# A change to a kernel

A Trainium2 kernel in raw Bass. Each change is traced through the code before it is run; then its result is given, and at the end why.

## The inputs

From the reference program:

~~~python
D_MODEL = 1024
BATCH = 1
SEQ = 1024
DEPTH = 2
DEC_BATCH = 1
DEC_SEQ = 32
PAST_LEN = 1024
CHUNK = 64
QBLOCK = 128
D_MIX = D_MODEL
M_HEADS = 8
M_DK = 64
M_DV = 64
M_WIDTH = M_HEADS * M_DV
A_HEADS = 8
NOPE_DIM = 64
ROPE_DIM = 32
V_DIM = 64
A_WIDTH = A_HEADS * V_DIM
Q_RANK = 256
KV_RANK = 256
ROPE_THETA = 10000.0
D_FF = -(-8 * D_MODEL // (3 * 256)) * 256
RMS_EPS = 1e-6
F_BIAS_INIT = 3.0
ATTN_SCALE = (NOPE_DIM + ROPE_DIM) ** -0.5
IN_SIZES = (M_HEADS * M_DK, M_HEADS * M_DK, M_WIDTH, M_WIDTH, 2 * M_HEADS, Q_RANK, KV_RANK, ROPE_DIM)
D_IN = 2 * M_HEADS * M_DK + 2 * M_WIDTH + 2 * M_HEADS + Q_RANK + KV_RANK + ROPE_DIM
kernel_name = "hymba_mlstm_mla_streaming_step"
_drawn_inputs = setup_inputs
def setup_inputs(seed: int = 0) -> dict:
    key = jax.random.key(seed)
    ks = jax.random.split(key, 24)
    f32 = jnp.float32
    def nrm(k, shape, scale):
        return jax.random.normal(k, shape, f32) * scale
    def gain(k, shape):
        return 1.0 + 0.05 * jax.random.normal(k, shape, f32)
    b_gates = jnp.concatenate([nrm(ks[8], (DEPTH, M_HEADS), 0.1),
                               F_BIAS_INIT + nrm(ks[9], (DEPTH, M_HEADS), 0.5)], axis=-1)
    return {
        "x_prompt": nrm(ks[0], (BATCH, SEQ, D_MODEL), 1.0),
        "x_sample": nrm(ks[1], (DEC_BATCH, DEC_SEQ, D_MODEL), 1.0),
        "cache_ckv": nrm(ks[2], (DEPTH, DEC_BATCH, PAST_LEN, KV_RANK), 1.0),
        "cache_krope": nrm(ks[3], (DEPTH, DEC_BATCH, PAST_LEN, ROPE_DIM), 1.0),
        "state_mlstm_C": nrm(ks[4], (DEPTH, DEC_BATCH, M_HEADS, M_DK, M_DV), 0.5),
        "state_mlstm_n": nrm(ks[5], (DEPTH, DEC_BATCH, M_HEADS, M_DK), 0.5),
        "state_mlstm_m": nrm(ks[6], (DEPTH, DEC_BATCH, M_HEADS), 1.0),
        "g_pre_mix": gain(ks[10], (DEPTH, D_MODEL)),
        "g_post_mix": gain(ks[11], (DEPTH, D_MODEL)),
        "g_pre_ffn": gain(ks[12], (DEPTH, D_MODEL)),
        "g_post_ffn": gain(ks[13], (DEPTH, D_MODEL)),
        "w_in": nrm(ks[7], (DEPTH, D_MODEL, D_IN), D_MODEL ** -0.5),
        "b_gates": b_gates,
        "g_mlstm_head": gain(ks[14], (DEPTH, M_WIDTH)),
        "g_q_norm": gain(ks[15], (DEPTH, Q_RANK)),
        "w_uq": nrm(ks[16], (DEPTH, Q_RANK, A_HEADS * (NOPE_DIM + ROPE_DIM)), Q_RANK ** -0.5),
        "g_kv_norm": gain(ks[17], (DEPTH, KV_RANK)),
        "w_ukv": nrm(ks[18], (DEPTH, KV_RANK, A_HEADS * (NOPE_DIM + V_DIM)), KV_RANK ** -0.5),
        "w_out": nrm(ks[19], (DEPTH, D_MIX, D_MODEL), D_MIX ** -0.5),
        "w_ffn_in": nrm(ks[20], (DEPTH, D_MODEL, 2 * D_FF), D_MODEL ** -0.5),
        "w_ffn_out": nrm(ks[21], (DEPTH, D_FF, D_MODEL), D_FF ** -0.5),
    }
def setup_inputs(seed=0):
    import zlib
    import numpy as np
    out = dict(_drawn_inputs(seed))
    spreads = {}
    factors = {'g_q_norm': 4.183}
    for name, (base, spread) in spreads.items():
        noise = np.random.default_rng([zlib.crc32(name.encode()), seed]).standard_normal(out[name].shape)
        drawn = base * np.exp(spread * noise) if base else spread * noise
        out[name] = jnp.asarray(drawn.astype(out[name].dtype))
    for name, factor in factors.items():
        out[name] = (out[name] * factor).astype(out[name].dtype)
    return out
~~~

## The kernel

This version passes the check below. Parts that the changes do not touch are left out, as marked.

~~~python
from contextlib import ExitStack
import concourse.bass as bass
from concourse import mybir
F32 = mybir.dt.float32
F32R = mybir.dt.float32r
ALU = mybir.AluOpType
ACT = mybir.ActivationFunctionType
AX = mybir.AxisListType.X
P = 128
D = 1024
KT = D // P
SEQ, DEC, PAST = 1024, 32, 1024
T = SEQ + DEC
# ... lines 14 to 16 left out
HEADS, HD = 8, 64
PAIRS = HEADS // 2
# ... lines 19 to 23 left out
CH = 9
TP = CH * P
CG = 3
KEYS = T + PAST
HB = HD + 1
SLAB = 1024
BANK = 512
# ... lines 31 to 55 left out
def encoder_step(nc, a, o):
    with ExitStack() as ctx:
        base = -(-nc.sbuf_base // 32) * 32
        room = (nc.sbuf_usable_end - base) // 32 * 32
        ctx.enter_context(nc.sbuf_tensor("arena", [P, room // 4], F32))
        place = [0]
        def home(name, col, cols, dt=F32, rows=P):
            return nc.alloc_sbuf_tensor_at(name, [rows, cols], dt, offset=base + 4 * col)
# ... lines 64 to 68 left out
        def sem(name):
            return ctx.enter_context(nc.semaphore(name))
        X = sb("residual", KT * T)
        Y = sb("branch", KT * T)
# ... lines 73 to 77 left out
        W2 = sb("work", 2 * T)
# ... lines 79 to 83 left out
        UROW = sb("b_minus_m", TP, rows=8)
        TRIG = home("trig", UCOL, T)[64:128, :]
        IDN = sb("identity", P)
        ONES = sb("ones", P)
        CM = sb("causal", P)
# ... lines 89 to 93 left out
        BG = sb("gate_bias", LAYERS * 3, rows=8)
        SEL = sb("pair_select", PAIRS * P, rows=8)
        DEC_ALL = sb("decay_by_pair", PAIRS * CH)
# ... lines 97 to 100 left out
        PS = ctx.enter_context(nc.psum_tensor("acc", [P, 8 * BANK], F32))
        x_spill = nc.dram_tensor("x_spill", [P, KT * T], F32, kind="Internal").ap()
        def bank(b, w, rows=(0, P), off=0):
            return PS[rows[0]:rows[1], b * BANK + off:b * BANK + off + w]
        def pset(s, rows=(0, P)):
            return PS[rows[0]:rows[1], 3 * s * BANK:3 * (s + 1) * BANK].rearrange("p (n c) -> p n c", n=3)[:, :, 0:TG]
        def by(ap, n):
            return ap.rearrange("p (n c) -> p n c", n=n)
# ... lines 109 to 114 left out
        def yt(k):
            return Y[:, k * T:(k + 1) * T]
        QT, KTT, VT, OM = X[:, 0:TP], X[:, TP:2 * TP], X[:, 2 * TP:3 * TP], X[:, 3 * TP:3 * TP + T]
        KW = X[:, 4 * TP:5 * TP]
        VX = X[:, 5 * TP:5 * TP + CH * 2 * HB]
        C0 = 5 * TP + CH * 2 * HB
        CS = X[:, C0:C0 + 11 * 2 * HB]
        def cs(c, rows=(0, P), cols=(0, 2 * HB)):
            return X[rows[0]:rows[1], C0 + c * 2 * HB + cols[0]:C0 + c * 2 * HB + cols[1]]
        def gt(i, c0=0, c1=TP):
            return Y[0:8, i * TP + c0:i * TP + c1]
        G4 = 5 * TP
        QTS = (QT, Y[:, 4 * T:4 * T + TP])
        KTS = (KTT, Y[:, 4 * T + TP:4 * T + 2 * TP])
        OMS = (OM, RS)
        PTG = (W2[:, 0:6 * P], Y[:, 4 * T + 2 * TP:4 * T + 2 * TP + 6 * P])
        WT = W2[:, 6 * P:12 * P]
# ... lines 132 to 138 stand in the diff
        HEAD0, HEAD1 = STAGE + 8 * T, STAGE + 8 * T + 4 * SEQ
        QH = [home(f"q_hi{i}", c, SEQ, F32R) for i, c in enumerate((HEAD0, HEAD1))]
        QL = [home(f"q_lo{i}", c + SEQ, SEQ, F32R) for i, c in enumerate((HEAD0, HEAD1))]
        KH = [home(f"k_hi{i}", c + 2 * SEQ, SEQ, F32R) for i, c in enumerate((HEAD0, HEAD1))]
        KL = [home(f"k_lo{i}", c + 3 * SEQ, SEQ, F32R) for i, c in enumerate((HEAD0, HEAD1))]
        NAT, QA = home("latent_rows", HEAD1, CH * 288), home("sample_absorbed", HEAD1 + CH * 288, 512)
        OCH, OCL = home("sample_latent_hi", HEAD1 + CH * 288, 512, F32R), home("sample_latent_lo", HEAD1 + CH * 288 + 512, 512, F32R)
        CKN = home("cache_krope_rows", HEAD1 + 4 * SEQ, 256)
# ... lines 147 to 152 stand in the diff
        KRF = Y[64:96, 6 * T:6 * T + KEYS]
        KRRAW = 7 * T
        VN = X[:, 0:8 * 768]
        QF = X[0:96, 6144:6144 + SEQ]
        KF = X[0:64, 7168:7168 + SEQ], W2[0:64, T:T + SEQ]
        WUKT = W2[0:64, 0:2048]
        PR = [SS[:, 0:BANK], SS[:, BANK:2 * BANK], RS[:, 0:BANK], RS[:, BANK:2 * BANK]]
# ... lines 160 to 169 left out
        sq_ready, sq_added = sem("sq_ready"), sem("sq_added")
        csq_ready, csq_added = sem("csq_ready"), sem("csq_added")
        ms_ready, rs_ready = sem("ms_ready"), sem("rs_ready")
        scaled, hi_ready, h_ready, h_ready_pool = sem("scaled"), sem("hi_ready"), sem("h_ready"), sem("h_ready_pool")
        f_ready, softplus_ready, args_ready = sem("f_ready"), sem("softplus_ready"), sem("args_ready")
        gate_exps, gate_turned, gates_ready = sem("gate_exps"), sem("gate_turned"), sem("gates_ready")
        m_stored = sem("m_stored")
# ... lines 177 to 183 stand in the diff
        cache_loaded, rows_known = sem("cache_loaded"), sem("rows_known")
        lat_scaled, lat_hi, lat_ready = sem("lat_scaled"), sem("lat_hi"), sem("lat_ready")
        cache_turned, cache_taken, new_taken = sem("cache_turned"), sem("cache_taken"), sem("new_taken")
        kr_mul, kr_turned, kr_full = sem("kr_mul"), sem("kr_turned"), sem("kr_full")
        krope_hi, rows_set = sem("krope_hi"), sem("rows_set")
        nat_turned, nat_staged, nat_stored = sem("nat_turned"), sem("nat_staged"), sem("nat_stored")
# ... lines 190 to 264 left out
        def _(pool):
# ... lines 266 to 268 left out
            def split(l, slot, use, landed, count, to=None, to_use=None):
# ... lines 270 to 276 left out
                pool.tensor_tensor(lo, raw, hi, ALU.subtract).then_inc(slab_ready[to], 1)
# ... lines 278 to 280 left out
            def before_norm(l, i):
# ... lines 282 to 287 left out
                for k in LO_POOL:
                    pool.wait_ge(hi_ready, (l * 2 + i) * KT + k + 1)
                    pool.tensor_tensor(HL[:, k * T:(k + 1) * T], yt(k), HH[:, k * T:(k + 1) * T], ALU.subtract).then_inc(h_ready_pool, 1)
            with pool.Fori(0, LAYERS) as l:
# ... lines 292 to 302 left out
                pool.tensor_tensor(W2[64:128, T:2 * T], Y[64:128, KRRAW:KRRAW + T], TRIG, ALU.mult).then_inc(kr_mul, 1)
# ... lines 304 to 331 left out
                def lo_parts(h):
                    hd = l * HEADS + h
                    pool.wait_ge(qhi_ready, hd + 1)
                    pool.tensor_tensor(QL[h % 2][0:96], QF, QH[h % 2][0:96], ALU.subtract).then_inc(q_split, 1)
                    pool.drain()
                    pool.wait_ge(khi_ready, hd + 1)
                    pool.tensor_tensor(KL[h % 2][0:64], KF[h % 2], KH[h % 2][0:64], ALU.subtract).then_inc(k_split, 1)
# ... lines 339 to 346 left out
                pool.tensor_tensor(VN.rearrange("p (j c) -> p j c", c=192)[:, :, 64:128], one32, one32, ALU.mult).then_inc(v_ones, 1)
# ... lines 348 to 369 left out
        def _(pe):
# ... lines 371 to 412 left out
            for c in range(CH):
# ... lines 414 to 417 left out
                for k in range(KT):
                    src = Y[:, c * D + k * P:c * D + (k + 1) * P] if c < CH - 1 else W2[0:DEC, k * P:(k + 1) * P]
                    mm = pe.transpose(bank(2 * (c % 4), w, off=k * P), src, IDN[0:w, 0:w])
                mm.then_inc(in_turned, 1)
            pe.wait_ge(in_taken, CH)
            with pe.Fori(0, LAYERS) as l:
# ... lines 424 to 434 left out
                def mlstm(p, par):
                    u = l * PAIRS + p
# ... lines 437 to 439 left out
                    last = slice((CH - 1) * P, CH * P)
                    for c in range(CH - 1):
                        pe.transpose(PS[:, 3 * BANK + c * P:3 * BANK + (c + 1) * P], VT[:, c * P:(c + 1) * P], IDN[:, :])
                    pe.transpose(bank(7, P), VT[:, last], IDN[:, :])
                    pe.transpose(bank(7, P, off=P), KTS[par][:, last], IDN[:, :]).then_inc(kv_turned, 1)
                    for c in range(CH - 1):
                        mm = pe.transpose(PS[:, 5 * BANK + c * P:5 * BANK + (c + 1) * P], KTS[par][:, c * P:(c + 1) * P], IDN[:, :])
                    mm.then_inc(kv_turned, 1)
                    fill(p + 1, 0, 3)
                    pe.wait_ge(vx_ready, u + 1)
                    pe.wait_ge(kw_ready, u + 1)
                    for c in range(CH):
                        mm = pe.matmul(bank(3 + c // CG, 2 * HB, off=c % CG * 2 * HB), KW[:, c * P:(c + 1) * P],
                                       VX[:, c * 2 * HB:(c + 1) * 2 * HB], start=True, stop=True)
# ... lines 454 to 463 stand in the diff
                        n = u * 3 + g
                        if g:
                            pe.wait_ge(mout_done, n + 1)
                        for h in range(2):
                            r = slice(64 * h, 64 * h + 64)
                            for c in range(CG):
                                t = slice((g * CG + c) * P, (g * CG + c + 1) * P)
                                mm = pe.matmul(bank(5 + h, P, off=c * P), KTS[par][r, t], QTS[par][r, t], start=True, stop=True)
                        mm.then_inc(st_ready, 1)
# ... lines 473 to 479 stand in the diff
                        for c in range(CG):
                            t = (g * CG + c) * P
                            state = cs(g * CG + c) if g * CG + c < CH - 1 else cs(10)
                            mm = pe.matmul(bank(5, 2 * HB, off=c * 2 * HB), QTS[par][:, t:t + P], state, start=True, stop=True)
                        for h in range(2):
                            for c in range(CG):
                                j = (g * CG + c) * 2 * HB + h * HB
                                mm = pe.matmul(bank(7, HB, off=(2 * c + h) * HB), WT[:, (3 * h + c) * P:(3 * h + c + 1) * P],
                                               VX[:, j:j + HB], start=True, stop=True)
# ... lines 489 to 491 left out
                        for c in range(CG):
                            mm = pe.transpose(bank(6, P, off=c * P), HBUF[:, c * P:(c + 1) * P], IDN[:, :])
# ... lines 494 to 498 left out
                for c in range(CH):
                    mm = pe.transpose(PS[:, 3 * BANK + c * P:3 * BANK + (c + 1) * P], X[:, G4 + c * P:G4 + (c + 1) * P], IDN[:, :])
                for j in range(PAIRS):
                    mm = pe.matmul(bank(6, CH, off=j * CH), SEL[:, j * P:(j + 1) * P], SMALL[0:8, 40:40 + CH], start=True, stop=True)
                mm.then_inc(gate_turned, 1)
                fill(0, 2 * KT, 4 * KT)
# ... lines 505 to 513 stand in the diff
                pe.wait_ge(cache_loaded, (l + 1) * 32)
                for kt in range(2):
                    for t in range(8):
                        mm = pe.transpose(PS[:, 3 * BANK + (kt * 8 + t) * P:3 * BANK + (kt * 8 + t + 1) * P],
                                          CN[:, t * 256 + kt * P:t * 256 + (kt + 1) * P], IDN[:, :])
                mm.then_inc(cache_turned, 1)
# ... lines 520 to 524 left out
                for j in range(2 * HEADS):
                    h, k = j // 2, j % 2
                    out, src = PS[0:64, 3 * BANK + j * P:3 * BANK + (j + 1) * P], RAW[:, k * SLAB + h * P:k * SLAB + h * P + 64]
                    if j == 0:
                        pe.matmul(out, src, IDN[:, :], start=True, stop=True)
                    else:
                        mm = pe.transpose(out, src, IDN[:, :])
                mm.then_inc(wuk_turned, 1)
                pe.wait_ge(rs_ready, l * NORMS + 3)
                for t in range(8):
                    mm = pe.transpose(PS[0:ROPE, t * P:(t + 1) * P], CKN[:, t * ROPE:(t + 1) * ROPE], IDN[:, :])
                mm.then_inc(kr_turned, 1)
                def q_head(h):
                    for n in range(2):
                        for k in range(2):
                            w, x = slice(k * SLAB + h * P, k * SLAB + (h + 1) * P), slice(k * T + n * BANK, k * T + (n + 1) * BANK)
                            mm = three(bank(n, BANK), SH[:, w], SL[:, w], CQH[:, x], CQL[:, x], k == 0, k == 1)
# ... lines 542 to 545 left out
                def k_pair(p):
                    for n in range(2):
                        for k in range(2):
                            w, x = slice(k * SLAB + p * P, k * SLAB + (p + 1) * P), slice(k * T + n * BANK, k * T + (n + 1) * BANK)
                            mm = three(bank(n, BANK), WKH[:, w], WKL[:, w], CKH[:, x], CKL[:, x], k == 0, k == 1)
# ... lines 551 to 558 left out
                def turn_max(h, b):
                    pe.wait_ge(max_ready, l * HEADS + h + 1)
                    pe.transpose(bank(b, P, (0, 16)), MAXT[:, :], IDN[:, :]).then_inc(m_turned, 1)
# ... lines 562 to 573 left out
                for c in range(CH):
# ... lines 575 to 580 left out
                    pe.transpose(bank(b, ROPE, (0, w), 2 * P), KRF[:, c * P:c * P + w], IDN[64:96, 64:96]).then_inc(nat_turned, 1)
# ... lines 582 to 623 left out
                for e in range(2):
# ... lines 625 to 629 left out
                    pe.transpose(PS[0:DEC, at + SEQ:at + SEQ + P], src[:, 0:DEC], IDN[:, :]).then_inc(ss_turned, 1)
# ... lines 631 to 753 left out
        def _(act):
            def square(l, i, k, src):
                act.activation(W2[:, (k % 2) * T:(k % 2 + 1) * T], src, ACT.Square).then_inc(sq_ready, 1)
# ... lines 757 to 762 left out
            def rstd(l, i, width, out=RS):
# ... lines 764 to 766 left out
                act.activation(out[:, 0:T], out[:, 0:T], ACT.Exp, scale=-0.5).then_inc(rs_ready, 1)
            def hi_of_h(l, i):
                for k in range(KT):
                    act.wait_ge(scaled, l * 2 * KT + i * KT + k + 1)
                    act.activation(HH[:, k * T:(k + 1) * T], yt(k), ACT.Copy).then_inc(hi_ready, 1)
            act.dma_start(IDN[:, :], a["identity"]).then_inc(const_loaded, 16)
            act.dma_start(CM[:, :], a["causal"]).then_inc(const_loaded, 16)
# ... lines 774 to 779 left out
            act.dma_start(W2[0:DEC, 0:D], a["x_sample"][0, :, :]).then_inc(x_loaded[4], 16)
            with nc.allow_non_contiguous_dma("gains, once"):
# ... lines 782 to 792 left out
                for j in range(LAYERS):
                    for c in range(2):
                        act.dma_start(BG[:, 3 * j + c:3 * j + c + 1], a["b_gates"][j, c * HEADS:(c + 1) * HEADS].unsqueeze(1),
                                      allow_slow_non_contiguous=True).then_inc(const_loaded, 16)
                    act.dma_start(BG[:, 3 * j + 2:3 * j + 3], a["state_mlstm_m"][j, 0, :].unsqueeze(1),
                                  allow_slow_non_contiguous=True).then_inc(const_loaded, 16)
                act.dma_start(ONES[:, :], a["ones"]).then_inc(const_loaded, 16)
# ... lines 800 to 802 left out
            with act.Fori(0, LAYERS) as l:
                one = bass.ds(l, 1)
# ... lines 805 to 811 left out
                def fill(p, par, a, b):
                    for i in range(a // KT, b // KT):
                        act.wait_ge(tile_done, l * TILES + TILE_PAIRS + 4 * p + i + 1)
                        if isinstance(p, int) and p == PAIRS:
                            dst, func, scale = X[:, i * T:(i + 1) * T], ACT.Copy, 1.0
                        else:
                            dst, func, scale = ((QTS[par], ACT.Copy, 1.0), (KTS[par], ACT.Copy, HD ** -0.5), (VT, ACT.Copy, 1.0),
                                                (OMS[par], ACT.Sigmoid, 1.0))[i]
                        act.activation(by(dst[:, 0:T], 3), pset(0), func, scale=scale).then_inc(emptied[0], 1)
                act.wait_ge(f_ready, l + 1)
                act.activation(gt(3, 0, T), gt(2, 0, T), ACT.Exp)
                act.drain()
                act.activation(gt(3, 0, T), gt(3, 0, T), ACT.Ln, bias=CONST[0:8, 1:2]).then_inc(softplus_ready, 1)
# ... lines 825 to 827 left out
                act.activation(SMALL[0:8, 40:40 + CH], SMALL[0:8, 30:30 + CH], ACT.Exp)
                act.activation(X[0:8, G4:G4 + TP], gt(1), ACT.Exp).then_inc(gate_exps, 1)
                act.activation(X[32:40, G4:G4 + TP], gt(4), ACT.Exp).then_inc(gate_exps, 1)
                act.activation(X[64:72, G4:G4 + TP], gt(2), ACT.Exp, scale=-1.0).then_inc(gate_exps, 1)
                act.activation(X[96:104, G4:G4 + TP], gt(0), ACT.Copy).then_inc(gate_exps, 1)
# ... lines 833 to 839 stand in the diff
                    act.wait_ge(mixer_cleared, l + 1)
                    vx = VX.rearrange("p (c h e) -> p c h e", c=CH, h=2)[:, :, :, 0:HD]
                    act.activation(vx[:, CH - 1:CH], bank(7, P).rearrange("p (c h e) -> p c h e", c=1, h=2), ACT.Copy)
                    act.activation(vx[:, 0:CH - 1], PS[:, 3 * BANK:5 * BANK].rearrange("p (c h e) -> p c h e", c=CH - 1, h=2), ACT.Copy).then_inc(vx_ready, 1)
                    act.wait_ge(state_stored, u * 128 + 16)
                    for h in range(2):
                        r, j = (64 * h, 64 * h + 64), HB * h
                        act.dma_start(cs(10, r, (j, j + HD)), a["state_mlstm_C"][one, 0, bass.ds(2 * p + h, 1), :, :].rearrange("l h d e -> (l h d) e"))\
                           .then_inc(state_loaded, 16)
# ... lines 849 to 861 stand in the diff
                        n = u * 3 + g
                        f = 6 + 8 * g
                        fill(p + 1, 1 - par, f, f + 4)
                        if g < 2:
                            exps(g + 1)
                        act.wait_ge(ms_head, n + 1)
# ... lines 868 to 877 stand in the diff
                            r, j = (64 * h, 64 * h + 64), HB * h
                            act.dma_start(o[cn][one, 0, bass.ds(2 * p + h, 1), :, :].rearrange("l h d e -> (l h d) e"), cs(c, r, (j, j + HD)))\
                               .then_inc(state_stored, 16)
                            act.dma_start(o[nn][one, 0, bass.ds(2 * p + h, 1), :].rearrange("l h d -> (l h d)").unsqueeze(1), cs(c, r, (j + HD, j + HB)))\
# ... lines 882 to 891 stand in the diff
                act.drain()
# ... lines 893 to 899 stand in the diff
                act.activation(CT.rearrange("p (k c) -> p k c", k=2)[:, :, DEC:T], by(PS[:, 3 * BANK:7 * BANK], 2), ACT.Copy).then_inc(cache_taken, 1)
                for i in range(2):
                    if i == 1:
                        rstd(l, 2, RANK, LRS[1])
                    for j in range(2):
                        act.wait_ge(lat_scaled, l * 4 + 2 * i + j + 1)
                        act.activation((CQH, CKH)[i][:, j * T:(j + 1) * T], X[:, (2 * i + j) * T:(2 * i + j + 1) * T], ACT.Copy).then_inc(lat_hi, 1)
                act.wait_ge(wuk_turned, l + 1)
                act.activation(WUKT, PS[0:64, 3 * BANK:7 * BANK], ACT.Copy).then_inc(wuk_taken, 1)
                act.wait_ge(state_stored, (l + 1) * PAIRS * 128 + 16)
                def q_nope_part(h):
# ... lines 911 to 914 left out
                    act.activation(QF[0:64], PS[0:64, 0:SEQ], ACT.Copy).then_inc(q_nope, 1)
                def q_hi_part(h):
                    act.drain()
                    act.wait_ge(qf_ready, l * HEADS + h + 1)
                    act.activation(QH[h % 2][0:96], QF, ACT.Copy).then_inc(qhi_ready, 1)
                def k_hi_part(h):
                    act.wait_ge(kf_ready, l * HEADS + h + 1)
                    act.activation(KH[h % 2][0:64], KF[h % 2], ACT.Copy).then_inc(khi_ready, 1)
                q_nope_part(0)
                act.wait_ge(sq_proj, l + 1)
                act.activation(QS[0:64, :], bank(2, 256, (0, 64)), ACT.Copy).then_inc(sq_nope, 1)
                act.wait_ge(kr_full, l + 1)
                act.activation(KH[0][64:96], KRF[:, 0:SEQ], ACT.Copy).then_inc(krope_hi, 1)
                for c in range(CH):
                    w = P if c < CH - 1 else DEC
                    act.wait_ge(nat_turned, l * CH + c + 1)
                    act.activation(NAT[0:w, c * 288:(c + 1) * 288], bank(3 + c % 4, 288, (0, w)), ACT.Copy).then_inc(nat_staged, 1)
# ... lines 932 to 942 left out
                for kt in range(0, 8, 2):
# ... lines 944 to 946 left out
                    act.activation(v4[:, kt, :, 128:192], src[:, :, 1], ACT.Copy).then_inc(v_even, 1)
# ... lines 948 to 954 left out
                act.activation(PT9[0:DEC, P:2 * P], bank(2, P, (0, DEC)), ACT.Copy).then_inc(pt_second, 1)
                act.wait_ge(ss_mixed, l + 1)
                act.activation(OCH[:, :], bank(7, 512), ACT.Copy).then_inc(oc_hi, 1)
                def finish(h, e):
# ... lines 959 to 963 left out
                    act.activation(t, t, ACT.Exp, scale=-1.0).then_inc(rden_ready, 1)
                for h in range(HEADS):
                    hd, n = l * HEADS + h, h + 1
                    for b in range(NB):
# ... lines 968 to 971 left out
                        act.activation(PR[b % 4][:, 0:q1 - q0], bank(3 + b % 3, q1 - q0), ACT.Exp, scale=SCALE).then_inc(p_exp, 1)
# ... lines 973 to 976 left out
                        if n == 1 and b == 3:
                            act.wait_ge(attn_out, l + 1)
                            act.wait_ge(nat_stored, (l + 1) * 64)
                            act.activation(KH[1][64:96], KRF[:, 0:SEQ], ACT.Copy).then_inc(krope_hi, 1)
# ... lines 981 to 990 left out
                for k in range(KT):
                    act.activation(HH[:, k * T:(k + 1) * T], yt(k), ACT.Copy).then_inc(mix_hi, 1)
# ... lines 993 to 1002 left out
                act.activation(by(W2[:, 0:T], 3), pset(0), ACT.Silu).then_inc(emptied[0], 1)
                with act.Fori(0, FG - 1) as g:
# ... lines 1005 to 1007 left out
                    act.activation(by(W2[:, T:2 * T], 3), pset(0), ACT.Silu).then_inc(emptied[0], 1)
                    act.wait_ge(tile_done, base + 5)
                    act.activation(by(W2[:, 0:T], 3), pset(0), ACT.Silu).then_inc(emptied[0], 1)
                act.wait_ge(tile_done, l * TILES + TILE_FFN + 12 * (FG - 1) + 3)
                act.wait_ge(ff_ready, (l * FG + FG - 1) * 2 + 1)
                act.activation(by(W2[:, T:2 * T], 3), pset(0), ACT.Silu).then_inc(emptied[0], 1)
# ... lines 1014 to 1020 left out
            for c in range(CH):
                act.wait_ge(out_staged, c + 1)
                if c < CH - 1:
                    act.dma_start(o["y_prompt"][0, c * P:(c + 1) * P, :], Y[:, c * D:(c + 1) * D]).then_inc(out_stored, 16)
                else:
                    act.dma_start(o["y_sample"][0, :, :], W2[0:DEC, 0:D]).then_inc(out_stored, 16)
            act.wait_ge(out_stored, 16 * CH)
            act.wait_ge(m_stored, 32 * LAYERS)
            act.wait_ge(state_stored, 16 + 128 * PAIRS * LAYERS)
            act.wait_ge(nat_stored, 64 * LAYERS)
        @block.vector
        def _(dve):
            def add_square(l, i, k, n):
                dve.drain()
                dve.wait_ge(sq_ready, (l * 4 + i) * KT + k + 1)
                dve.tensor_tensor(SS[:, :], SS[:, :], W2[:, n * T:(n + 1) * T], ALU.add).then_inc(sq_added, 1)
            def normed(l, i, norm):
                dve.wait_ge(rs_ready, l * NORMS + norm + 1)
                gain = 0 if i == 0 else 2
                def lo(k):
                    if k in LO_DVE:
                        dve.wait_ge(hi_ready, l * 2 * KT + i * KT + k + 1)
                        dve.tensor_tensor(HL[:, k * T:(k + 1) * T], yt(k), HH[:, k * T:(k + 1) * T], ALU.subtract).then_inc(h_ready, 1)
# ... lines 1044 to 1050 left out
            def residual(l, norm, gain, signal):
                dve.wait_ge(rs_ready, l * NORMS + norm + 1)
                for k in range(KT):
# ... lines 1054 to 1056 left out
                    dve.tensor_tensor(xt(k), xt(k), yt(k), ALU.add).then_inc(signal, 1)
# ... lines 1058 to 1082 left out
            with dve.Fori(0, LAYERS) as l:
                normed(l, 0, 0)
                bias = lambda i: BG[:, bass.ds(l * 3 + i, 1)]
# ... lines 1086 to 1088 left out
                dve.tensor_copy(by(Y[64:128, KRRAW:KRRAW + T], 3), pset(0, (64, 128)))
                dve.tensor_scalar(g3(0), pset(0, (0, 8)), bias(0), None, ALU.add)
                dve.memset(gt(0, T, TP), NEG)
                dve.tensor_copy(g3(1), pset(0, (32, 40))).then_inc(emptied[0], 1)
                dve.drain()
                dve.tensor_scalar(gt(1, 0, T), gt(1, 0, T), bias(1), None, ALU.add)
                dve.drain()
                dve.scalar_tensor_tensor(out=gt(2, 0, T), in0=gt(1, 0, T), scalar=-1.0, in1=gt(1, 0, T), op0=ALU.mult, op1=ALU.min).then_inc(f_ready, 1)
                dve.memset(gt(4), 1.0)
                dve.memset(X[:, G4:G4 + TP], 0.0)
# ... lines 1099 to 1101 left out
                dve.scalar_tensor_tensor(out=gt(1, 0, T), in0=gt(1, 0, T), scalar=0.0, in1=gt(3, 0, T), op0=ALU.min, op1=ALU.subtract)
                dve.memset(gt(1, T, TP), 0.0)
                dve.drain()
                dve.tensor_tensor_scan(gt(2, 0, SEQ), gt(1, 0, SEQ), gt(0, 0, SEQ), 0.0, ALU.add, ALU.max)
                dve.tensor_tensor_scan(gt(2, SEQ, TP), gt(1, SEQ, TP), gt(0, SEQ, TP), bias(2), ALU.add, ALU.max)
                dve.tensor_tensor_scan(gt(3), gt(4), gt(1), 0.0, ALU.mult, ALU.add)
                dve.drain()
                dve.tensor_tensor(UROW[:, :], gt(3), gt(2), ALU.subtract)
# ... lines 1110 to 1114 left out
                dve.tensor_copy(SMALL[0:8, 28:29], bias(2))
                dve.tensor_tensor(gt(0), gt(0), gt(3), ALU.subtract)
                dve.drain()
                dve.tensor_copy(SMALL[0:8, 21:28], SMALL[0:8, 0:7])
                dve.tensor_tensor(SMALL[0:8, 10:19], SMALL[0:8, 10:19], SMALL[0:8, 0:9], ALU.subtract)
                dve.drain()
                dve.tensor_tensor(SMALL[0:8, 30:39], SMALL[0:8, 10:19], SMALL[0:8, 20:29], ALU.add)
                c9 = lambda ap: ap.rearrange("p (c t) -> p c t", c=CH)
                over = lambda ap: ap.unsqueeze(2).broadcast_to([8, CH, P])
                dve.tensor_tensor(c9(gt(1)), c9(UROW[:, :]), over(SMALL[0:8, 20:29]), ALU.add)
# ... lines 1125 to 1130 stand in the diff
                dve.tensor_copy(DEC_ALL[:, :], bank(6, PAIRS * CH))
                dve.drain()
                dve.memset(SMALL[0:8, 60:61], 0.0).then_inc(gates_ready, 1)
                for t in (*QTS, *KTS, VT):
                    dve.memset(t[:, T:TP], 0.0)
                dve.memset(VX, 1.0)
# ... lines 1137 to 1140 left out
                def mlstm(p, par):
                    u = l * PAIRS + p
                    ds = lambda start, n: slice(start, start + n) if isinstance(p, int) else bass.ds(start, n)
                    def per_token(q, c0, c1, inner):
                        cols = N4[:, :].rearrange("p (c j) -> p c j", c=CH)[:, c0:c1, ds(2 * p + 8 * q, 2)]
                        return cols.unsqueeze(3).broadcast_to([P, c1 - c0, 2, inner])
                    dve.wait_ge(kv_turned, u * 2 + 2)
# ... lines 1148 to 1167 stand in the diff
                                      PS[:, 3 * BANK:6 * BANK].rearrange("p (g r) -> p g r", g=3)[:, :, 0:6 * HB].rearrange("p g (c e) -> p g c e", c=3),
                                      BM[:, :].unsqueeze(1).unsqueeze(1).broadcast_to([P, 3, 3, 2 * HB]), ALU.mult).then_inc(states_ready, 1)
                    def chain(c0, c1):
                        for c in range(c0, c1):
                            src, dst = (c, c + 1) if c < CH - 1 else (10, 9)
                            dve.drain()
                            if c == CH - 1:
                                dve.wait_ge(state_loaded, (u + 1) * 64)
# ... lines 1176 to 1193 stand in the diff
                        dve.drain()
                        dve.tensor_tensor(T1, bank(7, 6 * HB), T1, ALU.add)
                        dve.drain()
                        den = c6(T1)[:, :, :, HD:HB].rearrange("p c h e -> p c (h e)")
                        r6 = SMALL[:, 32:38].rearrange("p (c h) -> p c h", c=3)
                        dve.scalar_tensor_tensor(out=r6, in0=den, scalar=-1.0, in1=den, op0=ALU.mult, op1=ALU.max)
                        dve.drain()
                        em = N4[:, :].rearrange("p (c j) -> p c j", c=CH)[:, g * CG:g * CG + 3, ds(2 * p + 16, 2)]
# ... lines 1202 to 1205 left out
                        wide = lambda ap: ap.rearrange("p (c h) -> p c h", c=3).unsqueeze(3).broadcast_to([P, 3, 2, HD])
                        dve.tensor_tensor(c6(HBUF), c6(T1)[:, :, :, 0:HD], wide(SMALL[:, 32:38]), ALU.mult)
                        dve.drain()
                        dve.tensor_tensor(SQ, HBUF, HBUF, ALU.mult)
                        dve.drain()
                        dve.tensor_reduce(SMALL[:, 48:54], SQ.rearrange("p (c e) -> p c e", c=6), AX, ALU.add).then_inc(ms_head, 1)
                        dve.wait_ge(rr_ready, n + 1)
                        dve.tensor_tensor(c6(HBUF), c6(HBUF), wide(SMALL[:, 48:54]), ALU.mult).then_inc(hn_ready, 1)
                        dve.wait_ge(ht_ready, n + 1)
                        w = 384 if g < 2 else 256 + DEC
# ... lines 1216 to 1224 stand in the diff
                    dve.tensor_tensor(LSUM[i][:, 0:T], LSQ[i][0], LSQ[i][1], ALU.add).then_inc(csq_added, 1)
                def scale_latent(i):
                    dve.wait_ge(rs_ready, l * NORMS + 2 + i)
                    for j in range(2):
                        t = X[:, (2 * i + j) * T:(2 * i + j + 1) * T]
                        dve.scalar_tensor_tensor(out=t, in0=t, scalar=GC[:, bass.ds(l * 4 + 2 * i + j, 1)], in1=LRS[i][:, 0:T],
                                                 op0=ALU.mult, op1=ALU.mult).then_inc(lat_scaled, 1)
                def latent_lo(i):
                    for j in range(2):
                        dve.wait_ge(lat_hi, l * 4 + 2 * i + j + 1)
                        dve.tensor_tensor((CQL, CKL)[i][:, j * T:(j + 1) * T], X[:, (2 * i + j) * T:(2 * i + j + 1) * T],
                                          (CQH, CKH)[i][:, j * T:(j + 1) * T], ALU.subtract).then_inc(lat_ready, 1)
                dve.wait_ge(kr_mul, l + 1)
                dve.tensor_tensor(KRF[:, 0:T], W2[64:96, T:2 * T], W2[96:128, T:2 * T], ALU.add)
# ... lines 1239 to 1242 left out
                dve.tensor_copy(KRF[:, T:KEYS], PS[0:ROPE, 0:PAST])
# ... lines 1244 to 1246 left out
                dve.tensor_copy(CT.rearrange("p (k c) -> p k c", k=2)[:, :, 0:DEC], by(X[:, 2 * T:4 * T], 2)[:, :, SEQ:T]).then_inc(new_taken, 1)
                def q_rope_part(h):
                    hd = l * HEADS + h
                    dve.wait_ge(q_proj, hd + 1)
                    dve.tensor_tensor(W2[64:128, T:T + SEQ], PS[64:128, 0:SEQ], TRIG[:, 0:SEQ], ALU.mult).then_inc(q_rope, 1)
# ... lines 1252 to 1255 left out
                    dve.tensor_tensor(QF[64:96], W2[64:96, T:T + SEQ], W2[96:128, T:T + SEQ], ALU.add).then_inc(qf_ready, 1)
                def k_parts(p):
                    dve.wait_ge(k_proj, l * PAIRS + p + 1)
                    if p:
                        dve.wait_ge(k_split, l * HEADS + 2 * p)
                    for e in range(2):
                        dve.tensor_copy(KF[e], PS[64 * e:64 * e + 64, 0:SEQ]).then_inc(kf_ready, 1)
# ... lines 1263 to 1271 left out
                def max_rows(h, b):
                    dve.wait_ge(m_turned, l * HEADS + h + 1)
                    dve.tensor_tensor(by(QH[h % 2][96:112], 8), bank(b, P, (0, 16)).unsqueeze(1).broadcast_to([16, 8, P]),
                                      DM[:, :].unsqueeze(2).broadcast_to([16, 8, P]), ALU.mult).then_inc(m_ready, 1)
                dve.wait_ge(state_stored, (l + 1) * PAIRS * 128 + 16)
# ... lines 1277 to 1282 left out
                dve.tensor_tensor(QS[64:96, :], W2[64:96, T:T + 256], W2[96:128, T:T + 256], ALU.add).then_inc(sq_rope, 1)
# ... lines 1284 to 1294 left out
                for e in range(2):
# ... lines 1296 to 1298 left out
                    dve.tensor_scalar(SMALL[:, 22 + e:23 + e], SMALL[:, 20 + e:21 + e], -SCALE, None, ALU.mult).then_inc(ss_max, 1)
                for e in range(2):
# ... lines 1301 to 1304 left out
                    dve.tensor_scalar(p, p, SMALL[:, 26 + e:27 + e], None, ALU.mult).then_inc(ss_probs, 1)
# ... lines 1306 to 1312 left out
                dve.tensor_tensor(OCL[:, :], bank(7, 512), OCH[:, :], ALU.subtract).then_inc(oc_lo, 1)
# ... lines 1314 to 1319 left out
                def finish(h, e):
# ... lines 1321 to 1323 left out
                    dve.tensor_tensor(Y[r, at:at + BANK], PS[r, (6 + e) * BANK:(7 + e) * BANK], W2[r, e * BANK:(e + 1) * BANK], ALU.mult).then_inc(prompt_out, 1)
# ... lines 1325 to 1339 left out
                for k in range(KT):
                    dve.wait_ge(mix_hi, l * KT + k + 1)
                    dve.tensor_tensor(HL[:, k * T:(k + 1) * T], yt(k), HH[:, k * T:(k + 1) * T], ALU.subtract).then_inc(mix_ready, 1)
                dve.memset(SS[:, :], 0.0)
                dve.drain()
                with dve.Fori(0, KT // 2) as m:
                    for i in range(2):
                        dve.wait_ge(tile_done, l * TILES + TILE_OUT + 2 * m + i + 1)
                        dve.tensor_copy(by(Y[:, bass.ds((2 * m + i) * T, T)], 3), pset(i)).then_inc(emptied[i], 1)
# ... lines 1349 to 1357 left out
                def inner(g, j, tile, gate_emptied):
# ... lines 1359 to 1361 left out
                    dve.tensor_tensor(by(W2[:, w], 3), pset(1), by(W2[:, w], 3), ALU.mult).then_inc(emptied[1], 1)
# ... lines 1363 to 1365 left out
                    dve.tensor_tensor(RL[:, f], W2[:, w], RH[:, f], ALU.subtract).then_inc(ff_ready, 1)
                def outer(tile, s0, last=False):
                    for m in range(KT):
                        s = (s0 + m) % 2
                        dve.wait_ge(tile_done, tile + m + 1)
                        dve.tensor_tensor(by(yt(m), 3), pset(s), by(yt(m), 3), ALU.add).then_inc(emptied[s], 1)
# ... lines 1372 to 1440 left out
~~~

## The check

Each version is built for the chip and then run in the instruction-level simulator with its race detector on. The run must end, and the outputs must be finite and agree with the reference within bounds. A version can fail by a data race, a semaphore race, a deadlock, NaN or inf, wrong values, a read of memory that it has not written, or a refusal by the build. The simulator fills memory that was never written with NaN and refuses most reads of bytes that still belong to an earlier tile.

## Change 1, to the kernel above

~~~diff
--- before.py
+++ after.py
@@ -132,7 +132,7 @@
         LSQ = (W2[:, 0:T], W2[:, T:2 * T]), (X[:, 4 * T:5 * T], RS[:, :])
         LSUM = SS, X[:, 4 * T:5 * T]
         LRS = RS, W2[:, 0:T]
-        T1, UM = W2[:, 12 * P:12 * P + 3 * 2 * HB], Y[0:8, 7 * T:7 * T + 6 * P]
+        T1 = W2[:, 12 * P:12 * P + 3 * 2 * HB]
         HBUF, SQ = SS[:, 0:3 * P], SS[:, 3 * P:6 * P]
         CQH, CQL = home("cq_hi", STAGE, 2 * T, F32R), home("cq_lo", STAGE + 2 * T, 2 * T, F32R)
         CKH, CKL = home("ckv_hi", STAGE + 4 * T, 2 * T, F32R), home("ckv_lo", STAGE + 6 * T, 2 * T, F32R)
@@ -147,6 +147,8 @@
         W0 = STAGE + 16 * T
         WKH, WKL = home("w_ukv_hi", W0, 2 * SLAB, F32R), home("w_ukv_lo", W0 + 2 * SLAB, 2 * SLAB, F32R)
         CN = home("cache_ckv_rows", W0 + 4 * SLAB, 2048)
+        UHI, ULO = home("u_hi", W0, TP, F32R, 8), home("u_lo", W0 + TP, TP, F32R, 8)
+        IDR, CMR = home("identity_r", W0 + 2 * TP, P, F32R), home("causal_r", W0 + 2 * TP + P, P, F32R)
         CT = Y[:, 4 * T:6 * T]
         PTT = Y[:, 4 * T:4 * T + 2048]
         QS, PT9 = home("sample_q", N4COL, 256), home("sample_p_new", N4COL, 256)
@@ -177,7 +179,7 @@
         mixer_cleared = sem("mixer_cleared")
         state_loaded, state_stored, states_ready = sem("state_loaded"), sem("state_stored"), sem("states_ready")
         kv_turned, vx_ready, kw_ready, upd_ready = sem("kv_turned"), sem("vx_ready"), sem("kw_ready"), sem("upd_ready")
-        um_ready, u_ready, dm_ready, pt_ready = sem("um_ready"), sem("u_ready"), sem("dm_ready"), sem("pt_ready")
+        u_split, u_ready, pt_ready = sem("u_split"), sem("u_ready"), sem("pt_ready")
         st_ready, w_ready, num_ready = sem("st_ready"), sem("w_ready"), sem("num_ready")
         ms_head, rr_ready, hn_ready, ht_ready = sem("ms_head"), sem("rr_ready"), sem("hn_ready"), sem("ht_ready")
         mout_done = sem("mout_done")
@@ -454,10 +456,14 @@
                     mm.then_inc(upd_ready, 1)
                     fill(p + 1, 3, 6)
                     def u_rows(g):
-                        pe.wait_ge(um_ready, u * 3 + g + 1)
+                        t = slice(g * 3 * P, (g + 1) * 3 * P)
                         for h in range(2):
-                            mm = pe.matmul(bank(3 + h, 3 * P), ONES[0:8, :], UM[0:8, h * 384:(h + 1) * 384], start=True, stop=True)
+                            row = IDR[0:8, 2 * p + h:2 * p + h + 1].broadcast_to([8, P])
+                            pe.matmul(bank(3 + h, 3 * P), row, UHI[:, t], start=True, stop=False)
+                            pe.matmul(bank(3 + h, 3 * P), row, ULO[:, t], start=False, stop=False)
+                            mm = pe.matmul(by(bank(3 + h, 3 * P), 3), IDR[:, :], CMR[:, :].unsqueeze(1).broadcast_to([P, 3, P]), start=False, stop=True)
                         mm.then_inc(u_ready, 1)
+                    pe.wait_ge(u_split, l + 1)
                     pe.wait_ge(states_ready, u + 1)
                     u_rows(0)
                     for g in range(3):
@@ -473,7 +479,7 @@
                         f = 6 + 8 * g
                         fill(p + 1, f, f + 2)
                         if g < 2:
-                            pe.wait_ge(dm_ready, n + 1)
+                            pe.wait_ge(pt_ready, n + 1)
                             u_rows(g + 1)
                         fill(p + 1, f + 2, f + 4)
                         pe.wait_ge(w_ready, n + 1)
@@ -505,9 +511,8 @@
                 pe.drain().then_inc(slab_free[1], 1)
                 pe.wait_ge(gates_ready, l + 1)
                 mlstm(0, 0)
-                with pe.Fori(0, PAIRS // 2 - 1) as i:
-                    mlstm(2 * i + 1, 1)
-                    mlstm(2 * i + 2, 0)
+                mlstm(1, 1)
+                mlstm(2, 0)
                 mlstm(PAIRS - 1, 1)
                 pe.wait_ge(mout_done, l * PAIRS * 3 + PAIRS * 3 + 1)
                 mean_square(l, 1, csq_added, l * 2 + 1)
@@ -833,7 +838,7 @@
                 with nc.allow_non_contiguous_dma("last m of each head"):
                     act.dma_start(o["m_prompt"][one, 0, :].rearrange("l h -> h l"), SMALL[0:8, 7:8], allow_slow_non_contiguous=True).then_inc(m_stored, 16)
                     act.dma_start(o["m_sample"][one, 0, :].rearrange("l h -> h l"), SMALL[0:8, 8:9], allow_slow_non_contiguous=True).then_inc(m_stored, 16)
-                def mlstm(p, par, store=True):
+                def mlstm(p, par):
                     u = l * PAIRS + p
                     act.preload_act_table_set("natural_log_exp_and_others")
                     act.wait_ge(kv_turned, u * 2 + 1)
@@ -849,13 +854,15 @@
                         act.dma_start(cs(10, r, (j + HD, j + HB)), a["state_mlstm_n"][one, 0, bass.ds(2 * p + h, 1), :].rearrange("l h d -> (l h d)").unsqueeze(1))\
                            .then_inc(state_loaded, 16)
                     def exps(g):
-                        act.wait_ge(dm_ready, u * 3 + g + 1)
+                        act.wait_ge(u_ready, u * 3 + g + 1)
+                        if p or g >= 2:
+                            act.wait_ge(w_ready, u * 3 + g - 1)
                         for h in range(2):
                             for c in range(CG):
                                 q = PTG[g % 2][:, (3 * h + c) * P:(3 * h + c + 1) * P]
                                 j = (g * CG + c) * 32 + 24 + h
                                 bias = N4[:, j + 2 * p:j + 2 * p + 1] if isinstance(p, int) else N4[:, bass.ds(j + 2 * p, 1)]
-                                e = act.activation(q, q, ACT.Exp, bias=bias)
+                                e = act.activation(q, bank(3 + h, P, off=c * P), ACT.Exp, bias=bias)
                         e.then_inc(pt_ready, 1)
                     exps(0)
                     for g in range(3):
@@ -868,10 +875,10 @@
                         act.activation(SMALL[:, 48:54], SMALL[:, 48:54], ACT.Ln, bias=CONST[:, 0:1], scale=1.0 / HD)
                         act.drain()
                         act.activation(SMALL[:, 48:54], SMALL[:, 48:54], ACT.Exp, scale=-0.5).then_inc(rr_ready, 1)
+                        if g == 0:
+                            store_states(p)
                         fill(p + 1, 1 - par, f + 4, f + 8)
                     fill(p + 1, 1 - par, 30, 32)
-                    if store:
-                        store_states(p)
                 def store_states(p):
                     for cn, nn, c in (("C_prompt", "n_prompt", 8), ("C_sample", "n_sample", 9)):
                         for h in range(2):
@@ -882,10 +889,9 @@
                                .then_inc(state_stored, 16)
                 fill(0, 0, KT, 4 * KT)
                 mlstm(0, 0)
-                with act.Fori(0, PAIRS // 2 - 1) as i:
-                    mlstm(2 * i + 1, 1)
-                    mlstm(2 * i + 2, 0)
-                mlstm(PAIRS - 1, 1, store=False)
+                mlstm(1, 1)
+                mlstm(2, 0)
+                mlstm(PAIRS - 1, 1)
                 act.wait_ge(mout_done, (l + 1) * PAIRS * 3 + 1)
                 act.dma_start(CKN[:, :].rearrange("p (t c) -> p t c", t=8),
                               a["cache_krope"][one, 0, :, :].rearrange("l (t p) c -> p (l t) c", p=P)).then_inc(cache_loaded, 16)
@@ -893,7 +899,6 @@
                 for i in range(2):
                     for j in range(2):
                         act.activation(LSQ[i][j], X[:, (2 * i + j) * T:(2 * i + j + 1) * T], ACT.Square).then_inc(csq_ready, 1)
-                store_states(PAIRS - 1)
                 act.wait_ge(csq_added, l * 2 + 2)
                 rstd(l, 1, RANK, LRS[0])
                 act.wait_ge(cache_turned, l + 1)
@@ -1125,6 +1130,11 @@
                 dve.tensor_tensor(c9(gt(4)), c9(gt(0)), over(SMALL[0:8, 10:19]), ALU.add)
                 dve.drain()
                 dve.memset(SMALL[0:8, 60:61], 0.0).then_inc(args_ready, 1)
+                dve.tensor_copy(UHI[:, :], UROW[:, :])
+                dve.tensor_copy(IDR[:, :], IDN[:, :])
+                dve.tensor_copy(CMR[:, :], CM[:, :])
+                dve.drain()
+                dve.tensor_tensor(ULO[:, :], UROW[:, :], UHI[:, :], ALU.subtract).then_inc(u_split, 1)
                 dve.wait_ge(gate_turned, l + 1)
                 dve.tensor_copy(N4[:, :].rearrange("p (c q h) -> p c q h", c=CH, q=4),
                                 PS[:, 3 * BANK:3 * BANK + TP].rearrange("p (c q h) -> p c q h", c=CH, q=4)[:, :, :, 0:8])
@@ -1148,20 +1158,8 @@
                     kw = KW.rearrange("p (c h e) -> p c h e", c=CH, h=2)
                     dve.tensor_tensor(kw[:, 0:CH - 1], PS[:, 5 * BANK:7 * BANK].rearrange("p (c h e) -> p c h e", c=CH - 1, h=2),
                                       per_token(1, 0, CH - 1, HD), ALU.mult)
-                    dve.wait_ge(vx_ready, u + 1)
                     dve.tensor_tensor(kw[:, CH - 1:CH], bank(7, P, off=P).rearrange("p (c h e) -> p c h e", c=1, h=2),
                                       per_token(1, CH - 1, CH, HD), ALU.mult).then_inc(kw_ready, 1)
-                    def u_rows(g):
-                        for h in range(2):
-                            m = dve.tensor_scalar(UM[0:8, h * 384:(h + 1) * 384], UROW[:, g * 384:(g + 1) * 384],
-                                                  IDN[0:8, ds(2 * p + h, 1)], None, ALU.mult)
-                        m.then_inc(um_ready, 1)
-                    def exponents(g):
-                        dve.wait_ge(u_ready, u * 3 + g + 1)
-                        dve.tensor_tensor(PTG[g % 2].rearrange("p (h c t) -> p h c t", h=2, c=3),
-                                          PS[:, 3 * BANK:5 * BANK].rearrange("p (h r) -> p h r", h=2)[:, :, 0:384].rearrange("p h (c t) -> p h c t", c=3),
-                                          CM[:, :].unsqueeze(1).unsqueeze(1).broadcast_to([P, 2, 3, P]), ALU.add).then_inc(dm_ready, 1)
-                    u_rows(0)
                     dve.wait_ge(upd_ready, u + 1)
                     dve.wait_ge(state_stored, u * 128 + 16)
                     dve.tensor_tensor(X[:, C0 + 2 * HB:C0 + 10 * 2 * HB].rearrange("p (g c e) -> p g c e", g=3, c=3),
@@ -1176,18 +1174,13 @@
                             dve.scalar_tensor_tensor(out=cs(dst), in0=cs(src), scalar=DEC_ALL[:, ds(p * CH + c, 1)], in1=cs(dst),
                                                      op0=ALU.mult, op1=ALU.add)
                         dve.drain()
-                    exponents(0)
                     chain(1, CH)
                     for g in range(3):
                         n = u * 3 + g
-                        if g < 2:
-                            u_rows(g + 1)
                         dve.wait_ge(st_ready, n + 1)
                         dve.wait_ge(pt_ready, n + 1)
                         dve.tensor_tensor(by(WT, 2), PS[:, 5 * BANK:7 * BANK].rearrange("p (h r) -> p h r", h=2)[:, :, 0:384], by(PTG[g % 2], 2), ALU.mult)\
                            .then_inc(w_ready, 1)
-                        if g < 2:
-                            exponents(g + 1)
                         dve.wait_ge(num_ready, n + 1)
                         c6 = lambda ap: ap.rearrange("p (c h e) -> p c h e", c=3, h=2)
                         dve.tensor_tensor(c6(T1), c6(bank(5, 6 * HB)), per_token(0, g * CG, g * CG + 3, HB), ALU.mult)
@@ -1216,9 +1209,8 @@
                         dve.scalar_tensor_tensor(out=Y[:, ds(p * T + g * 384, w)], in0=bank(6, w), scalar=GM[:, bass.ds(l * PAIRS + p, 1)],
                                                  in1=OMS[par][:, g * 384:g * 384 + w], op0=ALU.mult, op1=ALU.mult).then_inc(mout_done, 1)
                 mlstm(0, 0)
-                with dve.Fori(0, PAIRS // 2 - 1) as i:
-                    mlstm(2 * i + 1, 1)
-                    mlstm(2 * i + 2, 0)
+                mlstm(1, 1)
+                mlstm(2, 0)
                 mlstm(PAIRS - 1, 1)
                 for i in range(2):
                     dve.wait_ge(csq_ready, l * 4 + 2 * i + 2)
~~~

### Trace

1. The hunks, in order.
 - UM (Y[0:8, 7T..]) is dropped; T1 stays.
 - New F32R tensors at W0: UHI (W0 to W0+1152, 8 rows), ULO (the next 1152), IDR at W0+2304, CMR at W0+2432. All lie under WKH/WKL (W0 to W0+4096).
 - um_ready and dm_ready go; u_split arrives.
 - PE `u_rows`: three accumulating matmuls per head into banks 3 and 4, after u_split and states_ready; the later gate is pt_ready.
 - The pair loops are unrolled on PE, ACT and DVE.
 - ACT `exps` reads banks 3 and 4, waits on u_ready and w_ready, and writes PTG.
 - `store_states(p)` moves to g == 0 of every pair.
 - DVE fills UHI, IDR, CMR and ULO and increments u_split.
 - DVE loses `dve.wait_ge(vx_ready, u + 1)`, `u_rows` and `exponents`.

2. Shapes and values of the new sum. The stationary `IDR[0:8, 2 * p + h:2 * p + h + 1].broadcast_to([8, P])` is K=8, M=128. The product with `UHI[:, t]` puts row 2p+h on all 128 partitions, 384 columns, and ULO adds the remainder. The third product, IDR (K=128) with CMR repeated three times, adds CM[s, t] to each chunk, the orientation that the removed `exponents` used. 384 fp32 are 1536 bytes, inside one bank. `start=True` stands on the first product only, and each head has its own bank, so neither group clears the other's bits. Splitting into high and low parts keeps the precision. Column step 0 of a stationary operand is inside the step range that the Trainium skill's TensorE page gives for fast weight load; the page states no other bar to it.

3. Who writes those names before the read? DVE copies UHI, IDR and CMR, drains, then writes ULO with `.then_inc(u_split, 1)`. Layer l reaches l+1, and PE has `pe.wait_ge(u_split, l + 1)` before `u_rows(0)`. The F32R outputs are written as F32R. UROW was written in full, all TP columns, with drains before. IDN and CM are constants that DVE also read in the old code; its load wait is in left-out lines. This step closes as far as printed.

4. Could the w_ukv split overwrite UHI during pair 3? The split call is in left-out pool lines. Printed evidence: `RAW[:, k * SLAB + h * P...]` must still hold raw w_ukv at the `wuk_turned` products, while SH holds w_uq at q_head. This suggests that w_uq passes through first, needing SH slots that pair 3's last fills still use. The last `u_rows(2)` precedes the fills of g=2 on PE, and matmuls complete in program order. This is evidence, not proof; no fault is shown.

5. Banks 3 and 4 between PE and ACT. `u_rows(g + 1)` follows `pe.wait_ge(pt_ready, n + 1)`, which ACT raises on the last of six activations reading those banks. After g=2, PE waits w_ready n+1, for which DVE waited pt_ready n+1, so the next pair's VT transposes come after the reads. `u_rows(0)` follows states_ready, after DVE's read of banks 3 to 5. Ordered.

6. PTG reuse. For pair u, g=0, the wait is w_ready >= 3u-1, yet PTG[0] was last read at n=3u-1, whose increment makes 3u. Is this one short? u_ready 3u+1 comes from PE after its own `pe.wait_ge(w_ready, n + 1)` at n=3u-1, which is 3u. The chain closes it. At g=1 the needed value is 3u-1 and the wait is 3u. At g=2 both are 3u+1. With p=0 in layer 1 the skipped wait is covered by the same PE chain.

7. Is there a wait cycle? At g=0 ACT does `fill(p + 1, 1 - par, 6, 10)`, that is tile i=0. PE completes that tile with fill 6..8 before waiting pt_ready n+1, already given by `exps(0)`. ACT's `exps(1)` then needs u_ready n+2, which follows on PE. g=1 has 14..16 likewise. At g=2 ACT awaits i=2, which PE fill 22..24 completes. No cycle.

8. Stores at g=0. `act.wait_ge(ms_head, n + 1)` precedes them, and DVE raises ms_head after `chain(1, CH)` and several drains, so cs(8) and cs(9) are final. Each pair adds 8 DMAs of 16 = 128. Pair u's waits on u*128+16, on both ACT and DVE, still cover every earlier store before CS or cs(10) is rewritten. The final value, 16 + 128·PAIRS·LAYERS, is unchanged.

9. The removed `dve.wait_ge(vx_ready, u + 1)`. PE puts the last V chunk at `bank(7, P)` and the last K chunk at `bank(7, P, off=P)`, the same bank on all 128 partitions. ACT, after `kv_turned` u*2+1 and mixer_cleared, reads `bank(7, P)` and then banks 3 and 4, and increments vx_ready. DVE, after `kv_turned` u*2+2, reads banks 5 and 6 and then `bank(7, P, off=P)`.
 Does anything else order the two bank-7 reads? kv_turned comes from PE before either read. kw_ready is awaited by PE, not by ACT before its read. upd_ready, which follows vx_ready through PE, is awaited by DVE only after this read. DVE's earlier waits in the pair concern PE only. mixer_cleared is waited at l+1, once per layer, and orders neither read against the other in pairs 1 to 3. So nothing orders them.

10. Do two reads matter, when their columns are disjoint? The Trainium skill's PSUM page says that ScalarE and VectorE reads of one bank and quadrant at the same time collide, reads against reads included, at disjoint columns too, and return wrong data. Elsewhere the printed code keeps the engines apart: q_nope reads rows 0 to 63 while q_rope reads 64 to 127, which are different quadrants, and the FFN's ACT uses pset(0) while DVE uses pset(1).

11. Can they meet in time? In pair 1, ACT first finishes `fill(p + 1, 1 - par, 30, 32)` of pair 0, a Sigmoid over 1056 columns, then preloads the exp table set, which can cost over a microsecond, and only then reads bank 7. Meanwhile PE runs 18 transposes, and DVE spends about a microsecond on 1024 PSUM elements before its bank-7 read. Both reads fall a few microseconds after the fill, so an overlap is plausible, though not certain.

12. Remaining places: `2 * p + h` and the bias column need an integer p, which the unrolling supplies. `store_states` is defined before the first call of `mlstm`. KW is read by PE only after kw_ready, and VX after vx_ready, so the lost wait harms no SBUF data.

13. Weighing. The new sum, the PTG reuse and the moved stores hold; the WKH overlay rests on left-out lines. The one printed defect is the bank-7 pair: ACT and DVE access the same bank and partitions with no order since the wait went. It is expected first as a PSUM bank conflict in the mLSTM's K/V evacuation. The remaining doubt is whether the check flags two reads, or whether their timing keeps them apart.

Verdict before the run: it fails with a data race (chance of passing: 36 in 100).

### Result

The version failed with a data race.

~~~text
PsumBankConflict: PSUM bank conflict (core 0): DVE READ(acc) and the earlier Activation READ(acc) both use PSUM bank 7, partitions 0-31, and nothing orders them: the earlier instruction is Activation instruction #66 and engine DVE is only synchronized with Activation instructions through #64.
Prior Instruction I-6625 : ACT Activation wait:S[mixer_cleared]>=R[Activation_tmp_6579] out=[dt.float32@residual_49_set+6800:[[8448, 128], [65, 2], [1, 64]]] in=[dt.float32@acc_set+3584:[[4096, 128], [1, 128]], 0, 1, 0] func=ActivationFunctionType.Copy 
Current Instruction I-8327 : DVE TensorTensor out=[dt.float32@residual_49_set+5632:[[8448, 128], [1, 128]]] in=[dt.float32@acc_set+3712:[[4096, 128], [1, 128]], dt.float32@gates_by_token_61_set+264:[[288, 128], [1, 2], [0, 64]]] op=AluOpType.mult  update:S[kw_ready]++1
~~~

## Trying a fix

Step 9 found it: the prior Activation read #66 is the VX copy of `bank(7, P)`, at 3584; the current DVE read is the KW multiply at 3712, updating `kw_ready`. Synchronisation reaches only #64, so the removed `vx_ready` wait must return before that multiply.

~~~diff
--- before.py
+++ after.py
@@ -1159,4 +1159,5 @@
                     dve.tensor_tensor(kw[:, 0:CH - 1], PS[:, 5 * BANK:7 * BANK].rearrange("p (c h e) -> p c h e", c=CH - 1, h=2),
                                       per_token(1, 0, CH - 1, HD), ALU.mult)
+                    dve.wait_ge(vx_ready, u + 1)
                     dve.tensor_tensor(kw[:, CH - 1:CH], bank(7, P, off=P).rearrange("p (c h e) -> p c h e", c=1, h=2),
                                       per_token(1, CH - 1, CH, HD), ALU.mult).then_inc(kw_ready, 1)
~~~

ACT raises `vx_ready` after both of its V copies, so the DVE read of bank 7 follows them. ACT reaches those copies without needing `kw_ready`, so no wait cycle arises, and the count `u + 1` matches one increment per pair. The remaining risk is a hidden second fault, chiefly the `u_hi` overlay on `w_ukv_hi`, whose split order rests on left-out lines. Passing is more likely than not. Chance of passing: 80 in 100.

The patched version passed the check.

The pass confirms that the restored wait closes the order that the check found missing; the patched version was not run on a chip. It cures the fault but adds more order than the two bank-7 reads need: `vx_ready` stands on the later copy from banks 3 and 4, so the last KW product can no longer overlap that copy. The change's removal of this one wait is given up. The forecast's overlay concern rested on left-out lines.

## Why change 1 failed

The deciding rule is bank by quadrant, not address. The Trainium skill's PSUM page counts ScalarE and VectorE reads at the same time as a collision, at disjoint columns too. Before the change, `dve.wait_ge(vx_ready, u + 1)` kept the two engines apart here, though no data passed between their operations.

On hardware the kernel is at risk when the two reads overlap: for such reads that page reports wrong data and an error. Whether they overlap in this kernel was not measured.

The trace in hindsight. Steps 9 and 10 decided it: the missing order and the bank rule. The result settles the doubt in step 13 whether two reads are flagged.

Step 2's "the page states no other bar to it" holds only if it speaks of the column step of 0. For fast weight load itself that page also asks for the full 128 columns and a dtype other than fp32.

Step 9 says that `mixer_cleared` is waited "once per layer". The wait stands inside `mlstm`, so ACT executes it in every pair; its target `l + 1` is what changes once per layer. The step's conclusion stands.

Step 10 is false in one place: "the FFN's ACT uses pset(0) while DVE uses pset(1)". In `outer`, DVE reads `pset(s)` with `s = (s0 + m) % 2`, so it reads `pset(0)` as well; the pair is not kept apart by bank.

Step 11's timing is a guess and was not needed, since the message rests on missing order. It looks at pair 1, while the gate operand's offset 264 is 8 · 32 + 8 + 2p with p = 0, so the reported read is in pair 0.

Step 12 is false in one place: the bias column does not need an integer p, since its line falls back to `N4[:, bass.ds(j + 2 * p, 1)]`. The plain slice of `IDR` and the test `if p or g >= 2` rely on an integer p.

Steps 3 and 4 rest partly on left-out lines; the patched version keeps the overlay and passes. Step 6's value one short also remains there, covered by the TensorE chain it named.

To carry over. When a wait is removed because its data dependency seems gone, check whether it also kept two engines apart in one PSUM bank and quadrant, counting reads against reads at disjoint columns.
